# A change to a kernel

A Trainium2 kernel in Tile. Each change is traced through the code before it is run; then its result is given, and at the end why.

## The inputs

From the reference program:

~~~python
D_MODEL = 1024
BATCH = 1
SEQ = 1024
DEPTH = 1
D_MIX = D_MODEL
ATTN_WIDTH = D_MIX // 2
HEAD_DIM = 64
N_HEADS = ATTN_WIDTH // HEAD_DIM
CONV_WIDTH = D_MIX - ATTN_WIDTH
CONV_GROUPS = CONV_WIDTH // HEAD_DIM
CONV_K = 31
D_IN = 3 * ATTN_WIDTH + N_HEADS + 2 * CONV_WIDTH
D_FF = int(math.ceil((8 * D_MODEL / 3) / 256) * 256)
Q_BLOCK = 128
N_MOD = 6
EPS = 1e-6
kernel_name = "fox_conformer_hymba_adaln_trunk"
_drawn_inputs = setup_inputs
def setup_inputs(seed: int = 0) -> dict:
    key = jax.random.key(seed)
    ks = jax.random.split(key, 24)
    f32 = jnp.float32
    L, D = DEPTH, D_MODEL
    def nrm(k, shape, s):
        return jax.random.normal(k, shape, f32) * s
    x = jax.random.normal(ks[0], (BATCH, SEQ, D), f32)
    c = jax.random.normal(ks[1], (BATCH, D), f32)
    w_in = jnp.concatenate([
        nrm(ks[2], (L, D, 3 * ATTN_WIDTH), D ** -0.5),
        nrm(ks[3], (L, D, N_HEADS), 0.5 * D ** -0.5),
        nrm(ks[4], (L, D, 2 * CONV_WIDTH), D ** -0.5),
    ], axis=-1)
    b_f = 2.5 + 0.5 * jax.random.normal(ks[5], (L, N_HEADS), f32)
    conv_w = nrm(ks[6], (L, CONV_K, CONV_WIDTH), CONV_K ** -0.5)
    conv_b = nrm(ks[7], (L, CONV_WIDTH), 0.01)
    conv_ln_g = 1.0 + nrm(ks[8], (L, CONV_WIDTH), 0.05)
    conv_ln_b = nrm(ks[9], (L, CONV_WIDTH), 0.01)
    w_o = nrm(ks[10], (L, D_MIX, D), D_MIX ** -0.5)
    w_ffn_in = nrm(ks[11], (L, D, 2 * D_FF), D ** -0.5)
    w_ffn_out = nrm(ks[12], (L, D_FF, D), D_FF ** -0.5)
    mix_pre_g = 1.0 + nrm(ks[13], (L, D), 0.05)
    mix_post_g = 1.0 + nrm(ks[14], (L, D), 0.05)
    ffn_pre_g = 1.0 + nrm(ks[15], (L, D), 0.05)
    ffn_post_g = 1.0 + nrm(ks[16], (L, D), 0.05)
    ada_w = nrm(ks[17], (L, D, N_MOD * D), 0.5 * D ** -0.5)
    ada_b = nrm(ks[18], (L, N_MOD * D), 0.01)
    return {"x": x, "c": c, "w_in": w_in, "b_f": b_f, "conv_w": conv_w, "conv_b": conv_b,
            "conv_ln_g": conv_ln_g, "conv_ln_b": conv_ln_b, "w_o": w_o,
            "w_ffn_in": w_ffn_in, "w_ffn_out": w_ffn_out,
            "mix_pre_g": mix_pre_g, "mix_post_g": mix_post_g,
            "ffn_pre_g": ffn_pre_g, "ffn_post_g": ffn_post_g,
            "ada_w": ada_w, "ada_b": ada_b}
def setup_inputs(seed=0):
    import zlib
    import numpy as np
    out = dict(_drawn_inputs(seed))
    spreads = {}
    factors = {'conv_b': 8.0,
     'conv_ln_g': 3.939,
     'conv_ln_b': 34.732,
     'mix_pre_g': 3.01,
     'mix_post_g': 3.767,
     'ffn_pre_g': 2.845,
     'ffn_post_g': 4.234,
     'ada_b': 3.682}
    for name, (base, spread) in spreads.items():
        noise = np.random.default_rng([zlib.crc32(name.encode()), seed]).standard_normal(out[name].shape)
        drawn = base * np.exp(spread * noise) if base else spread * noise
        out[name] = __import__('jax').numpy.asarray(drawn.astype(out[name].dtype))
    for name, factor in factors.items():
        out[name] = (out[name] * factor).astype(out[name].dtype)
    return out
~~~

## The kernel

This version passes the check below. Parts that the changes do not touch are left out, as marked.

~~~python
from contextlib import ExitStack
import concourse.bass as bass
import concourse.tile as tile
from concourse import mybir
from concourse.masks import make_identity
from concourse._compat import with_exitstack
F32 = mybir.dt.float32
F32R = mybir.dt.float32r
BF16 = mybir.dt.bfloat16
AF = mybir.ActivationFunctionType
ALU = mybir.AluOpType
PSUM = bass.MemoryType.PSUM
DRAM = bass.MemoryType.DRAM
P = 128
S = 1024
D = 1024
NK = D // P
NT = S // P
# ... lines 19 to 39 left out
):
# ... lines 41 to 48 left out
    def pool(name, bufs=1, side=None, space=None):
# ... lines 50 to 65 left out
    wst = ctx.enter_context(tc.tile_pool(name="wst", bufs=2))
# ... lines 67 to 115 left out
    def rows(r0, n, src):
        d = vrows[r0 : r0 + n, :] if r0 < C_FP else vrows2[r0 - C_FP : r0 - C_FP + n, :]
        (nc.gpsimd if 0 else nc.scalar).dma_start(d, src[0].rearrange("(r q) -> r q", q=P))
# ... lines 119 to 145 left out
    xhat = stp.tile([P, NT, D], F32, name="xhat", bufs=1)
    ss = cst.tile([P, NT], F32, name="ss")
    rstd = cst.tile([P, NT], F32, name="rstd")
    def rstd_of(dst, src, n):
        nc.gpsimd.tensor_scalar(dst, src, 1.0 / n, EPS, ALU.mult, ALU.add)
# ... lines 151 to 158 left out
    def x_scale(t):
        xt = xts.pop(t)
        if str(t) in '124':
# ... lines 162 to 172 left out
    def ada_sc(dst, src, m, j, pre0):
        nc.vector.scalar_tensor_tensor(
            dst, src, ab1[:, m * 8 + j : m * 8 + j + 1], vT[:, pre0 + j : pre0 + j + 1], ALU.add, ALU.mult)
    def ada_sh(dst, src, m, j):
        nc.vector.tensor_tensor(dst, src, vT[:, C_AB + m * 8 + j : C_AB + m * 8 + j + 1], ALU.add)
# ... lines 178 to 196 left out
    def ada_turn(j):
        acc, na = aacc.pop(j)
        w, npe = aw.pop(j), int('40100000'[j])
# ... lines 200 to 207 left out
    def ada_cols(pl, accs, engs):
# ... lines 209 to 217 left out
        for i in range(2 * NK):
            load(i + LP2)
            acc, wi = accs[i], w.pop(i)
            if engs[i] == "D":
                ada_acc(wi, acc)
            else:
# ... lines 224 to 230 left out
                while n > 1:
# ... lines 232 to 259 left out
    WT = 4 * 264
    def split(raw, hi, lo, eng):
        nc.scalar.copy(hi, raw)
        eng.tensor_tensor(lo, raw, hi.bitcast(F32), ALU.subtract)
    def wload(src, a, n, eng, pl=None):
        if pl is None:
            raw = wst.tile([P, WT], F32, tag="raw", name="raw", bufs=2)
            hi = wst.tile([P, WT], F32R, tag="whi", name="whi", bufs=2)
            lo = wst.tile([P, WT], F32R, tag="wlo", name="wlo", bufs=2)
        else:
            raw, hi, lo = [
                pl.tile([P, a * n], dt, name=nm) for nm, dt in (("raw1", F32), ("whi1", F32R), ("wlo1", F32R))]
        nc.sync.dma_start(raw[:, : a * n].rearrange("p (a n) -> p a n", n=n), src)
        split(raw[:, : a * n], hi[:, : a * n], lo[:, : a * n], eng)
        v = lambda t: t[:, : a * n].rearrange("p (a n) -> p a n", n=n)
        return v(hi), v(lo)
    def mm3(ps, sh, sl, mh, ml, first, last):
        nc.tensor.matmul(ps, sh, mh, start=first, stop=False)
        nc.tensor.matmul(ps, sh, ml, start=False, stop=False)
        nc.tensor.matmul(ps, sl, mh, start=False, stop=last)
    def rcopy(dst, src):
        nc.sync.dma_start(dst.bitcast(F32) if dst.dtype == F32R else dst,
                          src.bitcast(F32) if src.dtype == F32R else src)
# ... lines 283 to 290 left out
    def pump(n):
        for _ in range(min(n, len(pool_work))):
            pool_work.pop(0)()
# ... lines 294 to 297 left out
    def proj(col0, use, nxt=None):
        ahead(col0, lambda: wcol(col0))
        w = ready.pop(col0)
# ... lines 301 to 309 left out
    def tick(us):
        due[0] += us
        while due[0] >= 1.36:
# ... lines 313 to 353 left out
    def conv_pair(cb, u):
# ... lines 355 to 357 left out
        N, M = S // 2, CK // 2
        pa, pb = [psI.tile([P, 512], F32, tag="cs", name="csum", bufs=2) for _ in range(2)]
        sm = cvp.tile([P, N + M - 1], F32, tag="csm", name="csm", bufs=1)
# ... lines 361 to 370 left out
        later(v.tensor_tensor, sm, at(1, N + M - 1), at(2, N + M - 1), ALU.add)
# ... lines 372 to 374 left out
        for i in range(M):
            later(v.scalar_tensor_tensor, pb, sm[:, i : i + N - 1], cwn[:, cb, i : i + 1], pb, ALU.mult, ALU.add)
        later(v.scalar_tensor_tensor, acc[:, 1 : S - 1 : 2], sm[:, M : M + N - 1], w(CK - 1), pb, ALU.mult, ALU.subtract)
# ... lines 378 to 395 left out
    def g_load(i):
        col0 = (CG0, CV0)[i]
        graw[i] = wst.tile([P, WT], F32, tag="raw", name="raw", bufs=2)
        nc.sync.dma_start(graw[i][:, :D].rearrange("p (a n) -> p a n", n=P), w_in_v[:, :, col0 : col0 + P])
    def g_split(i):
        raw = graw.pop(i)
        hi = wst.tile([P, WT], F32R, tag="whi", name="whi", bufs=2)
        lo = wst.tile([P, WT], F32R, tag="wlo", name="wlo", bufs=2)
        split(raw[:, :D], hi[:, :D], lo[:, :D], nc.gpsimd if str(i) in '8' else nc.vector)
# ... lines 405 to 412 left out
    def h_scale(a, h):
        h32 = h32s[a, h] = stp.tile([P, 512], F32, tag="h32", name="h32", bufs=3)
        nc.scalar.activation(
            h32, tps.pop((a, h)), AF.Identity, bias=bcol[:, 0, a : a + 1], scale=acol[:, 0, a : a + 1])
    def h_split(a, h):
        split(h32s.pop((a, h)), hTh[:, a, HF[h]], hTl[:, a, HF[h]], nc.gpsimd)
# ... lines 419 to 444 left out
    def vw(g, z):
        n = 256 + (0 if g else NH)
        def f():
            if z == 0:
                raw = wst.tile([P, WT], F32, tag="raw", name="raw", bufs=2)
                hi = wst.tile([P, WT], F32R, tag="whi", name="whi", bufs=2)
                lo = wst.tile([P, WT], F32R, tag="wlo", name="wlo", bufs=2)
            else:
                raw, hi, lo = [vxp.tile([P, 4 * n], dt, name=f"{nm}{g}")
                               for nm, dt in (("vraw", F32), ("vhi", F32R), ("vlo", F32R))]
            v = lambda t: t[:, : 4 * n].rearrange("p (a n) -> p a n", n=n)
            nc.sync.dma_start(v(raw)[:, :, :256], w_in_v[:, 4 * z : 4 * z + 4, V0 + g * 256 : V0 + (g + 1) * 256])
            if g == 0:
                nc.sync.dma_start(v(raw)[:, :, 256:], w_in_v[:, 4 * z : 4 * z + 4, F0 : F0 + NH])
            split(raw[:, : 4 * n], hi[:, : 4 * n], lo[:, : 4 * n], WENG)
# ... lines 460 to 468 left out
    vv = vp.tile([P, NT, NH, 2, HD], F32R, name="vv")
# ... lines 470 to 478 left out
    ff = lsp.tile([P, NT, NH], F32, name="ff")
    zrow = lsp.tile([NH, 512], F32, name="zrow")
    nc.vector.memset(zrow, 0.0)
    def fgate():
        lt = lsp.tile([P, NT * NH], F32, name="lt")
        le = lsp.tile([P, NT * NH], F32, name="le")
        lu = lsp.tile([P, NT * NH], F32, name="lu")
        lw = lsp.tile([P, NT * NH], F32, name="lw")
# ... lines 487 to 508 left out
    for g in range(2):
# ... lines 510 to 514 left out
        ws = [ready.pop(("v", g, z)) for z in range(2)]
        for t in range(NT):
# ... lines 517 to 523 left out
            for a in range(NK):
                wh, wl = ws[a // 4]
# ... lines 526 to 551 left out
    def kq(pr, after=lambda: None):
# ... lines 553 to 623 left out
    def ada_step2():
        n = ASCH.pop(0)
# ... lines 626 to 643 left out
    def norm_step():
        for _ in range(LS):
            if nt[0] < NT:
                normed.append(conv_norm(nt[0]))
                nt[0] += 1
        while len(normed) > (LS if nt[0] < NT else 0):
            conv_silu(*normed.pop(0))
# ... lines 651 to 659 left out
    def nck0_tile():
        nck0.append(wst.tile([P, WT], F32, tag="raw", name="raw", bufs=2)[:, :S])
# ... lines 662 to 666 left out
    while normed or nt[0] < NT:
# ... lines 668 to 799 left out
    def w_o_work():
        tags = "raw,whi,wlo".split(",")
        raws = []
        def load(i):
            if i < NK:
                n, c = divmod(i, NK // 2)
                raws.append(wst.tile([P, WT], F32, tag=tags[i % len(tags)], name="raw", bufs=2)[:, :D].rearrange("p (a n) -> p a n", n=512))
# ... lines 807 to 846 left out
    def pv_step():
        if len(pend) >= LP or (pend and g is None):
            p = pend.pop(0)
# ... lines 850 to 858 left out
    while True:
        g = None
        if s >= 0:
            g = next(gs, None)
        if g is not None:
            g.transposes()
            g.high()
        if PO:
            pv_step()
        run = []
        want = lead + s * rate
        while nsc < want:
            c = next(sc, None)
            if c is None:
                nsc = 10 ** 9
                break
            nsc += 1
            c[0]()
            run.append(c)
        if 0 and g is not None:
            g.low()
        for f in defer:
            f()
        defer = []
        for c in run:
            c[1]()
        if not 0 and g is not None:
            g.low()
        for c in run:
            if c[2] is not None:
                c[2]()
                defer.append(c[3])
        if not PO:
            pv_step()
        if s >= W0 and (s - W0) % WS == 0 and nw < 17:
            next(wo, None)
            nw += 1
        if s > 0 and g is None and not pend:
            break
        if g is not None:
            pend.append(g)
        s += 1
    for f in defer:
        f()
    ms_es.close()
    atp_es.close()
    qkB_es.close()
    qkA_es.close()
    vp_es.close()
    psA_es.close()
    psB, psB_es = pool("psB", 1, space=PSUM)
    g2p, g2p_es = pool("g2p", 1)
    g2b = g2p.tile([P, D], F32, name="g2b")
    h2p, h2p_es = pool("h2p", 1)
    bop = {}
    def b_tiles(pl, ids):
        for i in ids:
            bop[i] = [pl.tile([P, 4, 512], F32R, name=f"b{i}{z}") for z in "hl"]
    b_tiles(h2p, (2, 4))
    bfp, bfp_es = pool("bfp", 1)
    bf = [[bfp.tile([P, 4, 512], F32, name=f"bf{k}{h}") for h in range(2)] for k in range(2)]
    b1 = bfp.tile([P, 4, 512], F32, name="b1")
    (b11, b12), (b21, b22) = bf
    def b_split(i, src):
        for a in range(4):
            split(src[:, a], bop[i][0][:, a], bop[i][1][:, a], nc.vector)
    def h2_t(xt, t):
        hh, cs = t // 4, slice(t % 4 * P, (t % 4 + 1) * P)
        for z in range(2):
            pt = tbank("ptr")
            for c in range(4):
                a = 4 * z + c
                nc.tensor.transpose(pt[:, c * P : (c + 1) * P], xt[:, a * P : (a + 1) * P], ident)
            for c in range(4):
                a = 4 * z + c
                dst, src = bf[z][hh][:, c, cs], pt[:, c * P : (c + 1) * P]
                sc, sh = acol[:, 1, a : a + 1], bcol[:, 1, a : a + 1]
                if t >= 7 and c % 2:
                    nc.vector.tensor_scalar(dst, src, sc, sh, ALU.mult, ALU.add)
                else:
                    nc.scalar.activation(dst, src, AF.Identity, bias=sh, scale=sc)
    def h2_sums(t):
        cs = slice(t % 4 * P, (t % 4 + 1) * P)
# ... lines 942 to 948 stand in the diff
    def fw_load(f):
        raws = []
        for c0 in (f * P, DFF + f * P):
            raw = wst.tile([P, WT], F32, tag="raw", name="raw", bufs=2)
            nc.sync.dma_start(raw[:, :D].rearrange("p (a n) -> p a n", n=P), w1_v[:, :, c0 : c0 + P])
            raws.append(raw)
        g, u = raws
        return {"11": g[:, :512], "12": g[:, 512:1024], "21": u[:, :512], "22": u[:, 512:1024]}
    AOPS = {1: ("11", ALU.add, "22"), 2: ("21", ALU.add, "22"), 3: ("11",), 4: ("22",),
            5: ("11", ALU.add, "12"), 6: ("21", ALU.subtract, "11"), 7: ("12", ALU.subtract, "22")}
    GROUPS = ((2, 4), (5, 1), (7, 3), (6,))
    fwp = {}
    def fw_tile(kind, ids):
        return fwp["l" if ids[0] == 2 else "r"].tile([P, 512 * len(ids)], F32R, name=f"fw{kind}{ids[0]}")
    def fw_operands(blk, ids):
# ... lines 964 to 970 stand in the diff
            if len(o) == 3:
                d = sm[:, z * 512 : (z + 1) * 512]
                nc.gpsimd.tensor_tensor(d, blk[o[0]], blk[o[2]], o[1])
                srcs.append(d)
            else:
                srcs.append(blk[o[0]])
        if len(ids) == 2 and all(len(AOPS[i]) == 3 for i in ids):
            split(sm, hi, lo, nc.vector)
        else:
            for z in range(len(ids)):
                zs = slice(z * 512, (z + 1) * 512)
                split(srcs[z], hi[:, zs], lo[:, zs], nc.vector)
        return {i: (hi[:, z * 512 : (z + 1) * 512], lo[:, z * 512 : (z + 1) * 512]) for z, i in enumerate(ids)}
    def fw_all(f):
        blk = fw_load(f)
        ws = {}
        for ids in GROUPS[1 if f < NE else 0 :]:
# ... lines 988 to 996 stand in the diff
        for z in (1, 0):
            zs = slice(z * 512, (z + 1) * 512)
            if z == 0:
                nc.gpsimd.tensor_tensor(u[:, zs], u[:, zs], u[:, 512:], ALU.add)
            split(u[:, zs], hi[:, zs], lo[:, zs], nc.vector)
        return {i: (hi[:, zs], lo[:, zs]) for i, zs in ((2, slice(0, 512)), (4, slice(512, 1024)))}
    def product(i, w):
        pt = psB.tile([P, 512], F32, tag="mm", name="mm", bufs=6)
        for a in range(4):
# ... lines 1006 to 1012 stand in the diff
    ss3 = cst.tile([P, 2], F32, name="ss3")
    def h2_tile(t, xt):
        h2_t(xt, t)
        if t == 3:
            with tc.high_priority(offset=-100):
                b_split(2, b11)
                for a in range(4):
                    nc.gpsimd.tensor_tensor(b1[:, a], b21[:, a], b11[:, a], ALU.subtract)
                b_split(4, b1)
        elif t > 3:
            h2_sums(t)
    def mix_load(t):
        ts_ = slice(t * P, (t + 1) * P)
        raw = wst.tile([P, WT], F32, tag="raw", name="raw", bufs=2)
        hi = wst.tile([P, WT], F32R, tag="whi", name="whi", bufs=2)
        lo = wst.tile([P, WT], F32R, tag="wlo", name="wlo", bufs=2)
        v = lambda t: t[:, :D].rearrange("p (a n) -> p a n", n=P)
        ml = wst.tile([P, WT], F32, tag="raw", name="raw", bufs=2)[:, :512].rearrange("p (a n) -> p a n", n=P)
        nc.sync.dma_start(ml, mixA_v[1, :, :, ts_])
        nc.sync.dma_start(v(raw)[:, :4], mixA_v[0, :, :, ts_])
        nc.sync.dma_start(v(raw)[:, 4:], mixC_v[:, :, ts_])
        (nc.vector if t in [int(z) for z in "0"] else nc.gpsimd).tensor_tensor(v(raw)[:, :4], v(raw)[:, :4], ml, ALU.add)
        split(raw[:, :D], hi[:, :D], lo[:, :D], WENG)
        return v(hi), v(lo)
    ew = []
# ... lines 1038 to 1049 stand in the diff
        pys = [psB.tile([P, 512], F32, tag="mm", name="py", bufs=6) for n in range(2)]
        for n in range(2):
            py = pys[n]
            for a in range(NK):
                if t == 0 and n == 1:
                    next(wo, None)
                mm3(py, mh[:, a], ml[:, a], woh[:, a, HF[n]], wol[:, a, HF[n]], a == 0, a == NK - 1)
            nc.scalar.activation(yt[:, HF[n]], py, AF.Square, accum_out=ss2[:, t, n : n + 1])
        nc.vector.tensor_tensor(ss2[:, t, 2:3], ss2[:, t, 0:1], ss2[:, t, 1:2], ALU.add)
        rstd_of(ss2[:, t, 3:4], ss2[:, t, 2:3], D)
        for n in range(2):
            nc.vector.scalar_tensor_tensor(
                yt[:, HF[n]], pys[n], ss2[:, t, 3:4], g1b[:, HF[n]], ALU.mult, ALU.mult)
        nc.vector.tensor_tensor(yt, yt, xt, ALU.add)
        nc.sync.dma_start(x1_d[t * P : (t + 1) * P, :], yt)
        nc.scalar.activation(xt, yt, AF.Square, accum_out=ss[:, t : t + 1])
# ... lines 1066 to 1083 stand in the diff
    ws = {}
# ... lines 1085 to 1098 stand in the diff
    def sums24(f, m, m4):
        m2, u0, p = [fwe.tile([P, 512], F32, tag=g, name=g, bufs=2) for g in ("m2", "u0", "p")]
        nc.scalar.copy(m2, m)
        tt(u0, m4, m2, add)
        if f < NE:
            nc.scalar.copy(p, m4)
# ... lines 1105 to 1118 stand in the diff
        ft(g)
    def out_operands(k):
        d, w = [wst.tile([P, WT], F32, tag="raw", name="raw", bufs=2) for _ in range(2)]
        hi = wst.tile([P, WT], F32R, tag="whi", name="whi", bufs=2)
        lo = wst.tile([P, WT], F32R, tag="wlo", name="wlo", bufs=2)
        nc.sync.dma_start(d[:, :512], act_d[k, :, HF[0]])
        for z in range(2):
            nc.sync.dma_start(w[:, z * 512 : (z + 1) * 512], w2_v[:, z * (NF // 2) + k, HF[1]])
        nc.gpsimd.tensor_tensor(d[:, 512:1024], w[:, :512], w[:, 512:1024], sub)
        split(d[:, :1024], hi[:, :1024], lo[:, :1024], nc.vector)
        return hi, lo
    for f in range(NF):
        cur = ws
        if f < NE:
            m2, u0, p, m4 = firsts[f]
        else:
            m = product(2, cur[2])
            m2, u0, p, m4 = sums24(f, m, product(4, cur[4]))
        m5, y = ft("m5"), ft("y")
        g0, g1, u1 = ft("g0"), ft("g1"), ft("u1", 2)
        if f + 1 < NF:
            ws = fw_all(f + 1)
        if f + 1 == NF:
            pre = [out_operands(k) for k in range(2)]
        m = product(5, cur[5])
        nc.scalar.copy(m5, m)
        tt(p, m4, m5, sub)
        m = product(1, cur[1])
        tt(g0, m, p, add)
        tt(y, m, m2, sub)
        m = product(7, cur[7])
        tt(g0, m, g0, add)
        m = product(3, cur[3])
        tt(g1, m, m5, add)
        tt(y, m, y, add)
        m = product(6, cur[6])
        tt(u1, m, y, add)
        for h, (g, u) in enumerate(((g0, u0), (g1, u1))):
            nc.scalar.activation(g, g, AF.Silu)
            (nc.vector if f == NF - 1 else nc.gpsimd).tensor_tensor(u, u, g, ALU.mult)
            ([nc.gpsimd, nc.scalar, nc.sync][0] if f >= NF - 1 else nc.sync).dma_start(act_d[f, :, HF[h]], u)
        if f >= 4:
            next(row2, None)
    for _ in row2:
        pass
    fw_es.close()
    fwe_es.close()
    h2r_es.close()
    fwr_es.close()
    h2q_es.close()
    h2p_es.close()
    psB_es.close()
    psT_es.close()
    NH2 = NF // 2
    psC, psC_es = pool("psC", 1, space=PSUM)
    op, op_es = pool("op", 1)
    ob, ob_es = pool("ob", 1, side="right")
    blocks = {}
    otiles = {}
    for b in ("a22", "b22"):
        for k in reversed(range(NH2)):
            otiles[b, k] = ob.tile([P, 512], F32, name=f"{b}{k}")
    def a_load(b, k):
        r, z = int(b[0]) - 1, int(b[1]) - 1
        if b == "22":
            t = otiles["a22", k]
        else:
            t = op.tile([P, 512], F32, tag=f"a11{k}" if b == "11" else f"ax{k}", name="ablk", bufs=1)
        nc.sync.dma_start(t, act_d[z * NH2 + k, :, HF[r]])
        blocks["a" + b, k] = t
    def w2_load(b, k):
        z, n = int(b[0]) - 1, int(b[1]) - 1
        if b == "22":
            t = otiles["b22", k]
        elif b == "11":
            t = op.tile([P, 512], F32, tag=f"b11{k}", name="bblk", bufs=1)
        else:
            t = op.tile([P, 512], F32, tag="bs", name="bblk", bufs=4)
        nc.sync.dma_start(t, w2_v[:, z * NH2 + k, HF[n]])
        blocks["b" + b, k] = t
    PRODS = (
        (3, ("11",), ("12", sub, "22"), ("a11", "b12", "b22")),
        (1, ("11", add, "22"), ("11", add, "22"), ("a22", "b11")),
        (4, ("22",), ("21", sub, "11"), ("b21",)),
        (7, ("12", sub, "22"), ("21", add, "22"), ("a12", "b21")),
        (5, ("11", add, "12"), ("22",), ("b12",)),
# ... lines 1205 to 1213 left out
    def operand_sums(pr, k):
        _, ao, bo, _ = pr
        sm = None
        if len(ao) == 3 or len(bo) == 3:
            if pr[0] == 6 and k >= NH2 - 4:
                sm = op.tile([P, 512], F32, tag="bs", name="sm6", bufs=4)
            else:
                sm = wst.tile([P, WT], F32, tag="raw", name="raw", bufs=2)
        srcs = []
        for z, (o, c) in enumerate(((ao, "a"), (bo, "b"))):
            zs = slice(z * 512, (z + 1) * 512)
            if len(o) == 3:
                eng = nc.vector if c == "b" and len(ao) == 3 else nc.gpsimd
                eng.tensor_tensor(sm[:, zs], blocks[c + o[0], k], blocks[c + o[2], k], o[1])
                srcs.append(sm[:, zs])
            else:
                srcs.append(blocks[c + o[0], k])
        return sm, srcs
    def operand_split(pr, sums, hi, lo):
        sm, srcs = sums
        if len(pr[1]) == 3 and len(pr[2]) == 3:
            split(sm[:, :1024], hi[:, :1024], lo[:, :1024], nc.vector)
# ... lines 1236 to 1239 left out
    def w2_sum(k):
        t = op.tile([P, 512], F32, name=f"bsum{k}", bufs=1)
        tt(t, blocks["b11", k], blocks["b12", k], add)
# ... lines 1243 to 1252 left out
    def sumsq(t, n, src):
        jk = op.tile([P, 512], BF16, tag="jk4", name="jk4", bufs=2)
        nc.scalar.activation(jk, src, AF.Square, accum_out=ss2[:, t, n : n + 1])
# ... lines 1256 to 1322 left out
    def prep_split(j):
# ... lines 1324 to 1333 left out
        else:
            hi = wst.tile([P, WT], F32R, tag="whi", name="whi", bufs=2)
            lo = wst.tile([P, WT], F32R, tag="wlo", name="wlo", bufs=2)
        if pr[0] == 6 and k >= NH2 - KL:
            late.append((k, hi, lo))
        operand_split(pr, sums.pop(j), hi, lo)
# ... lines 1340 to 1349 left out
    ops.update(enumerate(pre))
# ... lines 1351 to 1354 left out
    for j, (pr, k) in enumerate(seq):
# ... lines 1356 to 1363 left out
        if k >= 1:
            for _ in range(-(-len(pend) // max(1, NH2 - 2 - k))):
                pend.pop(0)[1]()
        hi, lo = ops.pop(j)
# ... lines 1368 to 1381 left out
    for t in range(3):
# ... lines 1383 to 1387 left out
        e = nc.gpsimd if str(t) in "012" else nc.vector
# ... lines 1389 to 1413 left out
    for c0, w, src in ((0, 512, C[21, 3]), (512, 256, y2[3][:, :256]), (768, 256, y2[3][:, 256:])):
        nc.vector.scalar_tensor_tensor(src, src, rs[:, 3:4], x1s[3][:, c0 : c0 + w], ALU.mult, ALU.add)
        nc.sync.dma_start(outd[7 * P :, c0 : c0 + w], src)
# ... lines 1417 to 1445 left out
~~~

## The check

Each version is built for the chip and then run in the instruction-level simulator with its race detector on. The run must end, and the outputs must be finite and agree with the reference within bounds. A version can fail by a data race, a semaphore race, a deadlock, NaN or inf, wrong values, a read of memory that it has not written, or a refusal by the build. The simulator fills memory that was never written with NaN and refuses most reads of bytes that still belong to an earlier tile. Tile gives a tile its slot at its first write; tiles of one tag take their slots in the order in which the code first writes them, while other ready work may be reordered; a deadlock over slots is found when the kernel is built.

## Change 1, to the kernel above

~~~diff
--- before.py
+++ after.py
@@ -942,7 +942,6 @@
         e = nc.vector if str(t) in "67" else nc.gpsimd
         e.tensor_tensor(b1[:, :, cs], b11[:, :, cs], b22[:, :, cs], ALU.add)
         e.tensor_tensor(b21[:, :, cs], b21[:, :, cs], b22[:, :, cs], ALU.add)
-        e = nc.vector if str(t) in "6" else nc.gpsimd
         e.tensor_tensor(b11[:, :, cs], b11[:, :, cs], b12[:, :, cs], ALU.add)
         e.tensor_tensor(b12[:, :, cs], b12[:, :, cs], b22[:, :, cs], ALU.subtract)
     yp, yp_es = pool("yp", 2)
@@ -964,7 +963,7 @@
         hi, lo = fw_tile("h", ids), fw_tile("l", ids)
         sm = None
         if any(len(AOPS[i]) == 3 for i in ids):
-            sm = fwp["s"].tile([P, 1024], F32, tag="sm", name="sm", bufs=fwp["n"])
+            sm = fwp["s"].tile([P, 1024], F32, tag=fwp["t"], name="sm", bufs=fwp["n"])
         srcs = []
         for z, i in enumerate(ids):
             o = AOPS[i]
@@ -988,9 +987,9 @@
             ws.update(fw_operands(blk, ids))
         return ws
     fw0, fw0_es = pool("fw0", 1)
-    fwp.update(s=fw0, n=1)
+    fwp.update(s=yp, n=2, t="yt")
     def early(f):
-        u = fw0.tile([P, 1024], F32, tag="sm", name="u_e", bufs=1)
+        u = wst.tile([P, WT], F32, tag="raw", name="raw", bufs=2)[:, :1024]
         hi, lo = [fw0.tile([P, 1024], F32R, name=f"e{z}{f}") for z in "hl"]
         nc.sync.dma_start(
             u.rearrange("p (a n) -> p a n", n=P), w1_v[:, :, DFF + f * P : DFF + (f + 1) * P])
@@ -1006,7 +1005,7 @@
             cs = slice(a * P, (a + 1) * P)
             mm3(pt, w[0][:, cs], w[1][:, cs], bop[i][0][:, a], bop[i][1][:, a], a == 0, a == 3)
         return pt
-    NE = 2
+    NE = 3
     first = []
     mixA_v = mixA.rearrange("z (a p) s -> z p a s", p=P)
     ss2 = cst.tile([P, NT, 4], F32, name="ss2")
@@ -1038,12 +1037,12 @@
     mx = {}
     done = []
     for t in range(NT):
+        mh, ml = mx.pop(t) if t in mx else mix_load(t)
+        if 1 and t + 1 < NT:
+            mx[t + 1] = mix_load(t + 1)
         if t == 6:
             with tc.high_priority(offset=-100):
                 ew.extend(early(f) for f in range(NE))
-        mh, ml = mx.pop(t) if t in mx else mix_load(t)
-        if 1 and t + 1 < NT:
-            mx[t + 1] = mix_load(t + 1)
         xt = yp.tile([P, D], F32, tag="xt2", name="xt2", bufs=4)
         nc.sync.dma_start(xt, xd[t * P : (t + 1) * P, :])
         yt = yp.tile([P, D], F32, tag="yt", name="yt", bufs=2)
@@ -1066,18 +1065,18 @@
         rstd_of(rstd[:, t : t + 1], ss[:, t : t + 1], D)
         (nc.vector if t == 7 else nc.gpsimd).tensor_scalar(xt, yt, rstd[:, t : t + 1], 0.0, ALU.mult, ALU.add)
         done.append((t, xt))
-        if len(done) > 1:
+        if len(done) > (2 if t < NT - 2 else 1):
             h2_tile(*done.pop(0))
     wop_es.close()
     h2q, h2q_es = pool("h2q", 1, side="right")
-    b_tiles(h2q, (7, 1, 5))
+    b_tiles(h2q, (1, 5))
     fwr, fwr_es = pool("fwr", 1, side="right")
     fwp["r"] = fwr
     for f in range(NE):
         ps = []
         for i in (2, 4):
             ps.append(product(i, ew[f][i]))
-            if (f, i) == ((0, 2), (0, 4), (1, 2), (1, 4))[2]:
+            if (f, i) == (NE - 1, 2):
                 h2_tile(*done.pop(0))
         first.append(ps)
     blk = fw_load(0)
@@ -1085,14 +1084,13 @@
     with tc.high_priority(offset=-60):
         for ids in GROUPS[1:3]:
             ws.update(fw_operands(blk, ids))
-    for i, src in ((5, b22), (1, b1), (7, b21)):
-        b_split(i, src)
-        if i == 1:
-            ws.update(fw_operands(blk, GROUPS[3]))
+    b_split(5, b22)
+    b_split(1, b1)
+    ws.update(fw_operands(blk, GROUPS[3]))
     fw0_es.close()
     yp_es.close()
     h2r, h2r_es = pool("h2r", 1, side="right")
-    b_tiles(h2r, (6, 3))
+    b_tiles(h2r, (6, 3, 7))
     fwe, fwe_es = pool("fwe", 1, side="right")
     add, sub = ALU.add, ALU.subtract
     tt = nc.vector.tensor_tensor
@@ -1105,14 +1103,14 @@
             m4 = p
         return m2, u0, p, m4
     firsts = [sums24(f, *first[f]) for f in range(NE)]
-    for i, src in ((3, b12), (6, b11)):
+    for i, src in ((7, b21), (3, b12), (6, b11)):
         b_split(i, src)
     bfp_es.close()
     fw, fw_es = pool("fw", 1)
     def ft(name, bufs=1):
         return fw.tile([P, 512], F32, tag=name, name=name, bufs=bufs)
     row2 = ada_row(fw, 5, ffn_post_g, g2b, 128, tbank)
-    fwp.update(l=fw, s=fw, n=2)
+    fwp.update(l=fw, s=fw, n=2, t="sm")
     for _ in range(2):
         fw.tile([P, 1024], F32, tag="sm", name="sm", bufs=2)
     for g in ("g0", "g1", "y"):
~~~

### Trace

1. Diff, hunk by hunk.
 - `h2_sums`: a second choice of engine is removed, so for t = 7 the `b11`/`b12` updates move from gpsimd to vector.
 - `fw_operands`: the `sm` tag becomes `fwp["t"]`.
 - `early`: `fwp` now points at `yp`, tag "yt", n=2. `u` moves from `fw0` "sm" to `wst` "raw".
 - `NE` goes from 2 to 3.
 - Mix loop: `early` is issued after `mix_load(t + 1)`.
 - `done` threshold: 2 for t < NT - 2, otherwise 1.
 - `b_tiles`: 7 moves from `h2q` to `h2r`. The pop in the product loop is keyed to `(NE - 1, 2)`.
 - `b_split` order: 5, 1, then 7, 3, 6 after `firsts`.
 - `fwp.update` now restores `t="sm"`.

2. `h2_sums`. For t = 7, `e` stays `nc.vector`. All operands are F32 tiles in `bfp`, so they are SBUF and legal there. The order of updates within a column slice stays `b1`, `b21`, `b11`, `b12`; Tile orders the overlaps. It closes on those operands.

3. `sm` in `yp`. Is the shape right for tag "yt"? `yt` is [P, D] = [128, 1024] F32 with bufs=2, and `sm` is [P, 1024] F32 with bufs=2: the same 4096 bytes per partition. Three `sm` tiles are written before `yp_es.close()`, for (5,1), (7,3) and (6). Each is released after its `split`, so the third takes a slot freed by the first. The last `yt` is done once `tensor_scalar(xt, yt, ...)` has read it. No cycle appears.

4. `u` in "raw", two slots. At t = 6 the code writes `ml` and `raw` of `mix_load(7)`, then the three `u` tiles. Each mix raw is freed by its `split`, and each `u` by its own splits into `fw0` tiles with unique names `e{z}{f}`. Does an `early` load need anything that stands behind a later raw? Its inputs are the DMA of `w1_v` and `fw0` space only. The chain always drains. Then `fw_load(0)` takes two raws, read by the three operand groups. That closes too.

5. Space. `fw0` held `sm` (4 KiB) plus two pairs of 8 KiB, 20 KiB in all; now it holds three pairs, 24 KiB. `h2q` goes from 48 to 32 KiB and `h2r` from 32 to 48 KiB, so their sum stays 80. At the `h2r` stage `fw0` is already closed, so nothing grows. In the mix phase growth is 4 KiB. The `wop` tiles are left out, so that total cannot be formed. If `woh` and `wol` are 32 KiB each (NK x 1024 x 4 bytes), the mix peak is 64 + 24 = 88, equal to the old later peak of 48 + 20 (`fwr`) + 20. That suggests a fit.

6. `NE = 3` and PSUM. The product loop makes six "mm" tiles with bufs=6, all live until `sums24`. The `py` tiles before them are freed by the `yt` writes. `h2_tile` in that loop uses `tbank("ptr")`, not "mm". Six fit exactly.

7. `sums24` called three times, with "m2", "u0" and "p" at bufs=2. Does the third call deadlock? Its `nc.scalar.copy(m2, m)` needs the `m2` of f = 0, which is last read by `tt(y, m, m2, sub)` in the main loop at f = 0. That trip needs "mm" slots: the first two calls free four of the six, and products 5, 1, 7, 3, 6 each read out before more are needed. The trip first-writes no "m2", "u0" or "p" tile. Ready work may pass the waiting copy, so trip 0 proceeds; its act DMA frees `u0` and the third call then runs. At f = 3, `sums24` writes its tiles after those. `ws` for f = 3 comes from `fw_all(3)`, whose slice starts at 0 because 3 < NE is false, so keys 2 and 4 exist. No deadlock is found.

8. The `done` list, run by hand. Each trip appends one and pops at most one, since the test is `if`.
 - t=0: length 1. t=1: length 2, and 2 > 2 is false.
 - t=2: length 3, pops tile 0, leaves 2.
 - t=3, 4, 5: pop tiles 1, 2, 3, leaving 2 each time (tiles 4 and 5 after t=5).
 - t=6: 6 < 6 is false, so the threshold is 1; length 3, pops tile 4, leaves 5 and 6.
 - t=7: length 3, pops tile 5, leaves 6 and 7.
 In the old code the threshold of 1 left just tile 7 after the loop.

9. Who pops the two that remain? The product loop runs (0,2), (0,4), (1,2), (1,4), (2,2), (2,4). `if (f, i) == (NE - 1, 2):` holds once, at (2,2), and `h2_tile(*done.pop(0))` takes tile 6. The printed lines from there to `bfp_es.close()` contain no further pop: `fw_load(0)`, the operand groups, `b_split` 5 and 1, the pool changes, `sums24`, `b_split` 7, 3, 6. Tile 7 stays in `done`.

10. What does tile 7 write? `h2_t(xt, 7)` has hh = 1 and cs = 384:512, so `dst = bf[z][1][:, c, cs]`: columns 384:512 of `b12` and `b22`, all four c. No other printed line writes those columns first; `h2_sums(7)`, which would modify `b12` there, also runs only from `h2_tile(7)`. For t=4, 5, 6 the columns written are 0:384.

11. First reader. `b_split(5, b22)` does `split(src[:, a], ...)` over all 512 columns, beginning with `nc.scalar.copy(hi, raw)`. So 128 columns of `b22` are read unwritten, on every schedule. `b_split(3, b12)` repeats it. The `bfp` bytes are either memory never written, which the simulator fills with NaN, or bytes of tiles from pools closed before, such as `atp` or `vp`, whose read is refused. Semaphores cannot help, because there is no writer to wait for.

12. The other half. `b1`, `b21` and `b11` at 384:512 keep values from tiles 0 to 3, since the sums are missed, so products 1, 7 and 6 would also be wrong. That lies behind step 11.

13. Weighing. Slots, PSUM and the reordered loads close on the lines above; the space total is only suggestive. The certain fault is the missing second pop: `b22[:, :, 384:512]` has no writer before `b_split(5, b22)`. The forecast is a read of memory that was never written or still holds another tile's data, with NaN as the form it would take if the read were let through.

Verdict before the run: it reads memory that it has not written, or goes out of bounds (chance of passing: 3 in 100).

### Result

The version read memory that it had not written, or went out of bounds.

~~~text
RuntimeError: Attempt to read data for sbuf tensor bf11_4972 (id: 660) accessed memory that's potentially conflicting with
  - q2_5_3822 (line 543, id: 494)
~~~

## Trying a fix

Step 11, by way of step 9: `bf11_4972` (id 660) is `bf[1][1]`, unpacked as `b22`. `q2_5_3822` (line 543, id 494) is the earlier owner of its bytes. Draining with `while` at t = 6 leaves one tile for the one later pop.

~~~diff
--- before.py
+++ after.py
@@ -1066,5 +1066,5 @@
         (nc.vector if t == 7 else nc.gpsimd).tensor_scalar(xt, yt, rstd[:, t : t + 1], 0.0, ALU.mult, ALU.add)
         done.append((t, xt))
-        if len(done) > (2 if t < NT - 2 else 1):
+        while len(done) > (2 if t < NT - 2 else 1):
             h2_tile(*done.pop(0))
     wop_es.close()
~~~

At t = 6 tiles 4 and 5 are popped, at t = 7 tile 6, and the pop at (2,2) takes tile 7, so every column of `b22` and `b12` has a writer. No pool or slot is added; the `xt2` tiles of t = 5 and 6 are released sooner. The build already accepted the space. The remaining risk is a wrong value hidden behind the refused read, for instance at the third `sums24`, which seems small. Chance of passing: 86 in 100.

The patched version passed the check.

The run bears out that the missing pop alone stopped the failing version, and the third `sums24` call passed here too. It does not show the chip, where the patched version was not run. The patch cures the fault: `h2_tile(7, ...)` now runs. All of the change stays; the longer lag now ends at t = 6, where the changed threshold drops to 1, while in the failing version two tiles still remained after t = 7. Popping at `i == 2 and f >= NE - 2` would be another place, not run.

## Why change 1 failed

The rule, from the check's own statement, is that most reads of bytes that still belong to an earlier tile are refused. No wait can help here, since the part of the tile that is read has no writer. Before the change the constant threshold 1 left only tile 7 after the loop, for the single later pop.

A chip would be harmed, by the code itself: stale bytes would feed product 5, and sequence tile 7 would never be transposed into `b12` and `b22` or summed (not run).

The trace in hindsight. Steps 8 and 9 decided it, and step 11 followed them to the tile that the message names.

Step 12 is false in "keep values from tiles 0 to 3": columns 384:512 of `b1`, `b21` and `b11` come from tile 3 alone, since `cs` is `t % 4 * P`. Its second fault, the missed sums, is gone from the patched version, where `h2_tile(7, ...)` runs.

Step 13 is too wide in "with NaN as the form it would take": that fits only bytes never written, while the message names bytes of `q2_5`, whose old values a read let through would give.

Step 3 is too narrow in "is done once `tensor_scalar(xt, yt, ...)` has read it": the store of `yt` to `x1_d` reads that tile too, so its slot is free only when the store has also ended. The store waits for no `sm` tile, so no cycle follows.

Step 5's mix total rested on a guess at `woh` and `wol`, and step 11's `atp` or `vp` was a guess too. The patched version changes one `if` to `while`, so the doubts over slots, space and the third `sums24` call are settled for build and simulator.

To carry over. When a deferred-work list gets a threshold that drops partway through a loop, run the list by hand across the drop: an `if` that pops one per trip, where each trip also appends one, can leave extra entries, so compare what remains with the pops after the loop and with the first whole-tile read.
